# A change to a kernel

A Trainium2 kernel in Tile for eight cores. Each change is traced through the code before it is run; then its result is given, and at the end why.

## The inputs

From the reference program:

~~~python
D_MODEL = 1024
BATCH = 1
SEQ = 4096
DEPTH = 1
D_MIX = D_MODEL
D_POOL = D_MIX // 2
D_MLSTM = D_MIX - D_POOL
POOL_WINDOWS = (2, 4, 8, 16)
N_POOL_GROUPS = len(POOL_WINDOWS)
POOL_GROUP_DIM = D_POOL // N_POOL_GROUPS
N_HEADS = 4
HEAD_DIM = D_MLSTM // N_HEADS
CONV_WIDTH = 4
CHUNK = 128
EPS = 1e-6
OFF_U = 0
OFF_ZP = OFF_U + D_POOL
OFF_Q = OFF_ZP + D_POOL
OFF_K = OFF_Q + D_MLSTM
OFF_V = OFF_K + D_MLSTM
OFF_O = OFF_V + D_MLSTM
OFF_ZM = OFF_O + D_MLSTM
OFF_G = OFF_ZM + D_MLSTM
D_IN_PROJ = OFF_G + 2 * N_HEADS
kernel_name = "hymba_pool_mlstm_adaln_block"
_drawn_inputs = setup_float32
def setup_float32(seed: int = 0) -> dict:
    key = jax.random.key(0)
    ks = jax.random.split(key, 16)
    nrm = jax.random.normal
    f32 = jnp.float32
    x = nrm(ks[0], (BATCH, SEQ, D_MODEL), f32)
    c = nrm(ks[1], (BATCH, D_MODEL), f32)
    norm_g = 1.0 + 0.02 * nrm(ks[2], (DEPTH, D_MODEL), f32)
    w_ada = 0.5 * D_MODEL ** -0.5 * nrm(ks[3], (DEPTH, D_MODEL, 3 * D_MODEL), f32)
    b_ada = 0.01 * nrm(ks[4], (DEPTH, 3 * D_MODEL), f32)
    w_in = D_MODEL ** -0.5 * nrm(ks[5], (DEPTH, D_MODEL, D_IN_PROJ), f32)
    b_igate = 0.1 * nrm(ks[6], (DEPTH, N_HEADS), f32)
    b_fgate = jnp.linspace(3.0, 6.0, N_HEADS, dtype=f32)[None, :] + 0.1 * nrm(ks[7], (DEPTH, N_HEADS), f32)
    b_gates = jnp.concatenate([b_igate, b_fgate], axis=-1)
    conv_w = 0.5 * nrm(ks[8], (DEPTH, CONV_WIDTH, 2 * D_MLSTM), f32)
    conv_b = 0.02 * nrm(ks[9], (DEPTH, 2 * D_MLSTM), f32)
    w_pool = POOL_GROUP_DIM ** -0.5 * nrm(ks[10], (DEPTH, N_POOL_GROUPS, POOL_GROUP_DIM, POOL_GROUP_DIM), f32)
    ls_pool = 1.0 + 0.1 * nrm(ks[11], (DEPTH, D_POOL), f32)
    mh_norm_g = 1.0 + 0.02 * nrm(ks[12], (DEPTH, D_MLSTM), f32)
    w_out = D_MIX ** -0.5 * nrm(ks[13], (DEPTH, D_MIX, D_MODEL), f32)
    final_g = 1.0 + 0.02 * nrm(ks[14], (D_MODEL,), f32)
    return {"x": x, "c": c, "norm_g": norm_g, "w_ada": w_ada, "b_ada": b_ada,
            "w_in": w_in, "b_gates": b_gates, "conv_w": conv_w, "conv_b": conv_b,
            "w_pool": w_pool, "ls_pool": ls_pool, "mh_norm_g": mh_norm_g,
            "w_out": w_out, "final_g": final_g}
def setup_float32(seed=0):
    import zlib
    import numpy as np
    out = dict(_drawn_inputs(seed))
    spreads = {}
    factors = {'norm_g': 8.0,
     'b_ada': 8.0,
     'conv_b': 64.0,
     'ls_pool': 3.945,
     'mh_norm_g': 64.0,
     'final_g': 8.827,
     'conv_w': 3.968}
    for name, (base, spread) in spreads.items():
        noise = np.random.default_rng([zlib.crc32(name.encode()), seed]).standard_normal(out[name].shape)
        drawn = base * np.exp(spread * noise) if base else spread * noise
        out[name] = __import__('jax').numpy.asarray(drawn.astype(out[name].dtype))
    for name, factor in factors.items():
        out[name] = (out[name] * factor).astype(out[name].dtype)
    return out
def setup_inputs():
    return {k: jnp.asarray(v).astype(jnp.bfloat16) for k, v in setup_float32(0).items()}
~~~

## The kernel

This version passes the check below. Parts that the changes do not touch are left out, as marked.

~~~python
import numpy as np
import ml_dtypes
import concourse.bass as bass
from concourse import mybir
from concourse.replica_groups import get_cc_xor_peer_info
F32 = mybir.dt.float32
BF = mybir.dt.bfloat16
AF = mybir.ActivationFunctionType
ALU = mybir.AluOpType
GROUPS = [list(range(8))]
D = 1024
NT = 256
HALO = 16
NH = NT + HALO
EPS = 1e-6
KAPPA = 1.0 / float(np.sqrt(128.0))
OFF = {"u": 0, "zp": 512, "q": 1024, "k": 1536, "v": 2048, "o": 2560, "zm": 3072, "g": 3584}
C_FLAG, C_INV, C_OA, C_OB, C_N = 0, 1, 65, 81, 97
def input_shard_spec():
    ax = ("core_a", "core_b", "hbm")
    return {"w_ada": (None, None, ax), "b_ada": (None, ax)}
def _core_table():
    t = np.zeros((8, 128, C_N), np.float32)
    for r in range(8):
        t[r, :, C_FLAG] = 0.0 if r == 0 else 1.0
        for g in range(4):
            w = 2 ** (g + 1)
            pos = np.arange(1, 17) if r == 0 else np.full(16, 100)
            t[r, :, C_INV + 16 * g:C_INV + 16 * (g + 1)] = 1.0 / np.minimum(pos, w)
        t[r, :, C_OA + r] = 1.0
        t[r, :, C_OB + 8 + r] = 1.0
    return t
def kernel(tc, ins, outs):
    nc = tc.nc
    from contextlib import ExitStack
    with ExitStack() as st:
        cst = st.enter_context(tc.tile_pool(name="cst", bufs=1))
        wk = st.enter_context(tc.tile_pool(name="wk", bufs=2))
        psum = st.enter_context(tc.tile_pool(name="ps", bufs=1, space=bass.MemoryType.PSUM))
        _body(tc, nc, ins, outs, cst, wk, psum, st)
def _body(tc, nc, ins, outs, cst, wk, psum, st):
    setup_cm = tc.tile_pool(name='setup', bufs=1)
    stp = setup_cm.__enter__()
    pid = nc.sync.partition_id()
    x, out = ins["x"], outs[0]
    identb_d = nc.inline_tensor(np.eye(128, dtype=ml_dtypes.bfloat16), name="identb")
    identf_d = nc.inline_tensor(np.eye(128, dtype=np.float32), name="identf")
# ... lines 48 to 67 left out
    def after(inst, prev, sync=True):
        cls = mybir.DependencyClass.Sync if sync else mybir.DependencyClass.NoSync
        tc.add_manual_dep(inst.ins, prev.ins.name, mybir.DependencyInfo(cls, mybir.DependencyReason.DATA), reason="order")
        return inst
    ssx = stp.tile([128, 5], F32, name="ssx")
    nc.vector.memset(ssx[:], 1.0)
    epst = cst.tile([128, 2], F32, name="epst")
    nc.vector.memset(epst[:], EPS)
    mhalf = cst.tile([128, 8], F32, name="mhalf")
    nc.gpsimd.memset(mhalf[:], -0.5)
    prm_r = stp.tile([64, 128], BF, name="prm_r")
    nc.sync.dma_start(out=prm_r[0:8, :], in_=ins["c"][0, :].rearrange("(k p) -> k p", p=128))
    identb = cst.tile([128, 128], BF, name="identb_s")
    nc.scalar.dma_start(out=identb[:], in_=identb_d[:])
    wada = stp.tile([128, 8, 384], BF, name="wada")
    nc.sync.dma_start(out=wada[:], in_=ins["w_ada"][0].rearrange("(k p) c -> p k c", p=128))
    bada = stp.tile([1, 384], BF, name="bada")
    nc.scalar.dma_start(out=bada[:], in_=ins["b_ada"][:, :])
    xt = cst.tile([128, 4, D], BF, name="xt")
    xh = stp.tile([32, D], BF, name="xh")
# ... lines 88 to 98 left out
    ct = cst.tile([128, C_N], F32, name="ct")
    nc.sync.dma_start(out=ct[:], in_=ct_d[bass.ds(pid, 1), :, :].rearrange("o p c -> p (o c)"))
    identf = stp.tile([128, 128], F32, name="identf_s")
    nc.sync.dma_start(out=identf[:], in_=identf_d[:])
    bg = stp.tile([36, 1], BF, name="bg")
# ... lines 104 to 106 left out
    wgr = stp.tile([128, 8, 8], BF, name="w_gr")
    nc.sync.dma_start(out=wgr[:], in_=wv[:, :, OFF["g"]:OFF["g"] + 8])
    wg = stp.tile([128, 8, 64], BF, name="w_g")
    nc.vector.memset(wg[:], 0.0)
    g3 = cst.tile([96, 2, NT], BF, name="g3")
    nc.vector.memset(g3[:], 0.0)
    mn3 = stp.tile([96, 32], BF, name="mn3")
    nc.vector.memset(mn3[:], 0.0)
    rows = stp.tile([36, 2, NT], F32, name="rows")
    nc.vector.memset(rows[:], 0.0)
    lneps = cst.tile([128, 1], F32, name="lneps")
    nc.vector.memset(lneps[:], float(np.log(EPS)))
    ones = stp.tile([4, NT], F32, name="ones")
    nc.vector.memset(ones[:], 1.0)
    def ps_pj(shape, dt=F32):
        return psum.tile(shape, dt, name="pj", tag="pj", bufs=3)
    def ps_tr(shape, dt=BF):
        return psum.tile(shape, dt, name="tr", tag="tr", bufs=1)
    def ps_sd(shape, dt=F32):
        return psum.tile(shape, dt, name="sd", tag="sd", bufs=2)
    def ps_nm(shape, dt=F32):
        return psum.tile(shape, dt, name="nm", tag="nm", bufs=2)
    mm = nc.tensor.matmul
    junk = stp.tile([128, D], BF, name="junk")
    junkd = stp.tile([128, D], BF, name="junkd")
    def square_dve(c):
        nc.vector.scalar_tensor_tensor(out=junkd[:], in0=xt[:, c, :], scalar=1.0, in1=xt[:, c, :], op0=ALU.mult, op1=ALU.mult,
                                       accum_out=ssx[:, c:c + 1])
# ... lines 135 to 137 left out
    with tc.high_priority():
        pt = ps_tr([128, 64])
        nc.tensor.transpose(pt[:, 0:8], prm_r[0:8, :], identb[0:8, 0:8])
        ccol = stp.tile([128, 8], F32, name="ccol")
        nc.vector.tensor_copy(ccol[:], pt[:, 0:8])
        scb = stp.tile([128, 8], BF, name="scb")
# ... lines 144 to 147 left out
        modrow = stp.tile([1, 384], F32, name="modrow")
        modrow_i = nc.vector.tensor_add(modrow[:], mps[:], bada[:])
        modall = stp.tile([8, 384], F32, name="modall")
        with tc.collective(replica_groups=GROUPS, shared_outs=[modall[:]], sems=1) as cc:
            inc = cc.remote_dma_broadcast_einops(modall[:], modrow[:], remote_sem=cc.sems[0],
                                                 repeat="R p c -> S (R p) c")
            cc.wait_inc(cc.sems[0], inc, acquire=[modall[:]])
            mod_trigger = cc.last_trigger
    pieces = []
    win = {}
    def wload(dst, src):
        i = nc.sync.dma_start(out=dst, in_=src)
        after(i, pieces[-2] if len(pieces) >= 2 else mod_trigger)
        pieces.append(i)
    wpool = cst.tile([128, 4, 128], BF, name="wpool")
    gsel_s = stp.tile([8, 3, 128], BF, name="gsel_s")
    fgb = cst.tile([128, D], BF, name="fgb")
    selneg = cst.tile([128, 4, 128], BF, name="selneg_s")
    self_s = stp.tile([4, 4, 128], F32, name="self_s")
    cmask = cst.tile([128, 128], BF, name="cmask_s")
    wmask = stp.tile([128, 2, 128], BF, name="wmask_s")
    for nm in ("k", "v", "q", "u", "zp", "zm", "o"):
        win[nm] = cst.tile([128, 8, 512], BF, name=f"w_{nm}", tag=f"w_{nm}")
# ... lines 171 to 179 left out
    wo = cst.tile([128, 8, D], BF, name="wo")
# ... lines 181 to 183 left out
    rsx = cst.tile([128, 5], F32, name="rsx")
    xn = stp.tile([128, 4, D], BF, name="xn")
    prm = cst.tile([128, 64], F32, name="prm")
    modc = cst.tile([128, 8, 3], F32, name="modc")
    mcf = modc[:].rearrange("p r j -> p (r j)")
    s1 = cst.tile([128, 8], F32, name="s1")
    hM = cst.tile([128, 8, 2 * NH], BF, name="hM")
    hMp = hM[:].rearrange("p k (a c) -> p k a c", a=2)
    hh = stp.tile([128, 8, 2, HALO], F32, name="hh")
    after(nc.scalar.activation(epst[:, 1:2], epst[:, 1:2], AF.Sqrt), silu_c, sync=False)
    def xnorm(c):
        n = 32 if c == 4 else 128
        src = xh[:] if c == 4 else xt[:, c, :]
        if c in (0, 4, 2):
            nc.scalar.activation(junk[0:n, :], src, AF.Square, accum_out=ssx[0:n, c:c + 1])
        elif c == 3:
            square_dve(3)
        nc.scalar.activation(rsx[0:n, c:c + 1], ssx[0:n, c:c + 1], AF.Sqrt, scale=1.0 / D, bias=epst[0:n, 0:1])
        nc.vector.reciprocal(rsx[0:n, c:c + 1], rsx[0:n, c:c + 1])
        nc.vector.tensor_scalar(out=xh[:] if c == 4 else xn[:, c, :], in0=src, scalar1=rsx[0:n, c:c + 1], scalar2=None, op0=ALU.mult)
    tph = ps_tr([128, 8, 32])
    xps = [ps_pj([128, 4, NT], BF), ps_pj([128, 4, NT], BF), ps_pj([128, 4, NT], BF), ps_sd([128, 4, NT], BF)]
    def xpose(c):
        p, i = c // 2, c % 2
        for k in range(8):
            nc.tensor.transpose(xps[2 * p + k // 4][:, k % 4, i * 128:(i + 1) * 128], xn[:, c, k * 128:(k + 1) * 128], identb[:])
    def modulate(p):
        for k in range(8):
            src = xps[2 * p + k // 4][:, k % 4, :]
            if k in (2, 4, 7):
                nc.scalar.activation(hMp[:, k, p, HALO:NH], src, AF.Identity, scale=s1[:, k:k + 1], bias=mcf[:, k:k + 1])
            else:
                nc.vector.tensor_scalar(out=hMp[:, k, p, HALO:NH], in0=src, scalar1=s1[:, k:k + 1], scalar2=mcf[:, k:k + 1],
                                        op0=ALU.mult, op1=ALU.add)
# ... lines 218 to 247 left out
    bgf = stp.tile([36, 1], F32, name="bgf")
    nc.gpsimd.tensor_copy(bgf[0:4, :], bg[0:4, :])
    nc.gpsimd.tensor_scalar(out=bgf[32:36, :], in0=bg[32:36, :], scalar1=-1.0, scalar2=None, op0=ALU.mult)
    sc = cst.tile([128, 8], F32, name="sc")
    nc.gpsimd.tensor_copy(sc[:, 0:4], prm[:, 24:28])
    nc.gpsimd.tensor_scalar(out=sc[:, 4:8], in0=prm[:, 28:32], scalar1=0.5, scalar2=None, op0=ALU.mult)
    last_mm = [None]
    def proj_ch(nm, b, p, lo=0):
        ps = ps_pj([128, NH])
        for k in range(8):
            last_mm[0] = mm(ps[:, lo:NH], win[nm][:, k, b * 128:(b + 1) * 128], hMp[:, k, p, lo:NH], start=(k == 0), stop=(k == 7))
        return ps
    def proj_tok(nm, tt, p):
        ps = ps_pj([128, 512])
        for k in range(8):
            last_mm[0] = mm(ps[:], hMp[:, k, p, HALO + tt * 128:HALO + (tt + 1) * 128], win[nm][:, k, :], start=(k == 0), stop=(k == 7))
        return ps
    def silu_done(i):
        if exp_gate[0] is not None:
            after(i, exp_gate[0], sync=False)
        last_silu[0] = i
    def conv_silu(ps, cb, dst, dve=False):
        acc = wk.tile([128, NT], F32, name="cacc", tag="cacc", bufs=6)
        if dve:
            nc.vector.tensor_scalar(out=acc[:], in0=ps[:, HALO:NH], scalar1=prm[:, 56 + cb:57 + cb], scalar2=prm[:, 16 + cb:17 + cb],
                                    op0=ALU.mult, op1=ALU.add)
        else:
            nc.scalar.activation(acc[:], ps[:, HALO:NH], AF.Identity, scale=prm[:, 32 + 24 + cb:33 + 24 + cb], bias=prm[:, 16 + cb:17 + cb])
        for j in (2, 1, 0):
            nc.vector.scalar_tensor_tensor(out=acc[:], in0=ps[:, HALO - 3 + j:NH - 3 + j], scalar=prm[:, 32 + 8 * j + cb:33 + 8 * j + cb],
                                           in1=acc[:], op0=ALU.mult, op1=ALU.add)
        i = nc.scalar.activation(dst, acc[:], AF.Silu)
        silu_done(i)
    last_silu = [None]
    exp_gate = [None]
    S = [dict() for _ in range(2)]
    gateb = [None]
    late = None
    def POOL(p):
        return cst if p == 0 else late
    def init(p):
        s = S[p]
        s["kT"] = POOL(p).tile([128, 4, NT], BF, name=f"kT{p}")
        s["qT"] = POOL(p).tile([128, 4, NT], BF, name=f"qT{p}")
        s["v1"] = POOL(p).tile([128, 2, 4, 130], BF, name=f"v1{p}")
        nc.gpsimd.memset(s["v1"][:, :, :, 128:130], 1.0)
        s["mixT"] = POOL(p).tile([128, 8, NT], BF, name=f"mixT{p}")
        s["og"] = POOL(p).tile([128, 2, 512], BF, name=f"og{p}")
        s["P"] = POOL(p).tile([128, 4, 384], BF, name=f"P{p}")
        s["cin"] = POOL(p).tile([128, 4, 129], BF, name=f"cin{p}")
        s["sl"] = cst.tile([128, 4, 129], BF, name=f"sl{p}")
        s["qt"] = s["qT"]
        s["yo"] = []
    def K(p, b):
        conv_silu(proj_ch("k", b, p, HALO - 4), 4 + b, S[p]["kT"][:, b, :], dve=(p == 1))
    def Q(p, b):
        conv_silu(proj_ch("q", b, p, HALO - 4), b, S[p]["qT"][:, b, :])
    def V(p, tt):
        ps = proj_tok("v", tt, p)
        dst, src = S[p]["v1"][:, tt, :, 0:128], ps[:].rearrange("p (h v) -> p h v", h=4)
        if p == 0:
            nc.scalar.copy(dst, src)
        else:
            nc.vector.tensor_copy(dst, src)
    def U(p, g):
        pu = proj_ch("u", g, p)
        u = wk.tile([128, NH], F32, name="u", tag="u", bufs=2)
        nc.scalar.copy(u[:], pu[:, 0:NH])
        cur, lo = u, 0
        for lev in range(g + 1):
            sh = 1 << lev
            nxt = wk.tile([128, NH], F32, name="ul", tag="ul", bufs=3)
            nlo = lo + sh
            S[p]["last_u"] = nc.gpsimd.tensor_tensor(out=nxt[:, nlo:NH], in0=cur[:, nlo:NH], in1=cur[:, nlo - sh:NH - sh], op=ALU.add)
            cur, lo = nxt, nlo
        pl = wk.tile([128, NT], BF, name="pl", tag="pl", bufs=4)
        iw = 1.0 / (2 << g)
        nc.vector.scalar_tensor_tensor(out=pl[:], in0=cur[:, HALO:NH], scalar=iw, in1=u[:, HALO:NH], op0=ALU.mult, op1=ALU.subtract)
        if p == 0:
            t16 = wk.tile([128, 16], F32, name="t16")
            nc.vector.tensor_mul(t16[:], cur[:, HALO:HALO + 16], ct[:, C_INV + 16 * g:C_INV + 16 * (g + 1)])
            nc.vector.tensor_sub(pl[:, 0:16], t16[:], u[:, HALO:HALO + 16])
        S[p][f"pl{g}"] = pl
    def ZP(p, g):
        pz = proj_ch("zp", g, p, HALO)
        zs = wk.tile([128, NT], BF, name="zs", tag="zs", bufs=4)
        silu_done(nc.scalar.activation(zs[:], pz[:, HALO:NH], AF.Silu))
        S[p][f"zs{g}"] = zs
    def PB(p, g):
        py = ps_sd([128, NT])
        mm(py[:], wpool[:, g, :], S[p][f"pl{g}"][:], start=True, stop=True)
        nc.vector.scalar_tensor_tensor(out=S[p]["mixT"][:, g, :], in0=py[:], scalar=sc[:, g:g + 1], in1=S[p][f"zs{g}"][:],
                                       op0=ALU.mult, op1=ALU.mult)
    def Z(p, tt):
        pz = proj_tok("zm", tt, p)
        t1 = wk.tile([128, 512], BF, name="ot1", tag="ot1", bufs=2)
        silu_done(nc.scalar.activation(t1[:], pz[:], AF.Silu))
        S[p][f"t1{tt}"] = t1
    def O(p, tt):
        po = proj_tok("o", tt, p)
        th2 = wk.tile([128, 512], BF, name="oth", tag="oth", bufs=2)
        silu_done(nc.scalar.activation(th2[:], po[:], AF.Tanh, scale=0.5))
        nc.vector.scalar_tensor_tensor(out=S[p]["og"][:, tt, :], in0=th2[:], scalar=1.0, in1=S[p][f"t1{tt}"][:], op0=ALU.add, op1=ALU.mult)
    def fold():
        for k in range(8):
            for n in range(2):
                sl = slice(n * 512, (n + 1) * 512)
                f = nc.gpsimd.tensor_tensor(out=wo[:, k, sl], in0=wo[:, k, sl], in1=gateb[0][:, sl], op=ALU.mult)
                if k == 0 and n == 0:
                    after(f, S[0]["last_u"], sync=False)
    def a2a(dst, src):
        with tc.collective(replica_groups=GROUPS, shared_outs=[dst[:]], sems=1) as cc:
            inc = cc.remote_dma_broadcast_einops(dst[:].rearrange("p h v -> p (h v)"), src[:].rearrange("p h v -> p (h v)"),
                                                 remote_sem=cc.sems[0], rearrange="R (S p) c -> S (R p) c", sizes={"S": 8})
            cc.wait_inc(cc.sems[0], inc, acquire=[dst[:]])
            return cc.last_trigger
    def ST(p):
        s = S[p]
        vw = cst.tile([128, 2, 4, 130], BF, name="vw")
        for tt in range(2):
            for h in range(4):
                nc.vector.tensor_scalar(out=vw[:, tt, h, :], in0=s["v1"][:, tt, h, :],
                                        scalar1=wse[:, 2 * p + tt, h:h + 1], scalar2=None, op0=ALU.mult)
        kt = wk.tile([128, 2, 4, 128], BF, name="ktok", tag="ktok", bufs=1)
        for tt in range(2):
            tp = ps_tr([128, 4, 128])
            for h in range(4):
                nc.tensor.transpose(tp[:, h, :], s["kT"][:, h, tt * 128:(tt + 1) * 128], identb[:])
            nc.vector.tensor_copy(kt[:, tt], tp[:])
        cs = cst.tile([128, 4, 129], BF, name="cs")
        for hp in range(2):
            ps = ps_nm([128, 2, 129])
            for hh_ in range(2):
                h = 2 * hp + hh_
                for tt in range(2):
                    mm(ps[:, hh_, :], kt[:, tt, h, :], vw[:, tt, h, 0:129], start=(tt == 0), stop=(tt == 1))
            nc.vector.tensor_copy(cs[:, 2 * hp:2 * hp + 2, :], ps[:])
        with tc.high_priority():
            a2a(s["sl"], cs)
    def CB(p):
        s = S[p]
        cc_ = cst.tile([128, 4, 129], BF, name="ccomb")
        terms = [(WC[0], S[0]["sl"])] if p == 0 else [(WC[1], S[0]["sl"]), (WC[2], s["sl"])]
        for hp in range(2):
            ps = ps_nm([128, 2, 129])
            for hh_ in range(2):
                h = 2 * hp + hh_
                for n, (W, sl) in enumerate(terms):
                    mm(ps[:, hh_, :], W[:, h, :], sl[:, h, :], start=(n == 0), stop=(n == len(terms) - 1))
            nc.vector.tensor_copy(cc_[:, 2 * hp:2 * hp + 2, :], ps[:])
        with tc.high_priority():
            s["trig"] = a2a(s["cin"], cc_)
    def DEC(p, h):
        dp = ps_sd([128, 3, 128])
        mm(dp[:, 0:2, :], selneg[0:96, h, :], g3[:, p, :].rearrange("k (a c) -> k a c", a=2), start=True, stop=False)
        mm(dp[:, 2, :], selneg[0:96, h, :], g3[:, p, 128:256], start=False, stop=False)
        mm(dp[:, 0:3:2, :], identb[:], cmask[:].unsqueeze(1).to_broadcast([128, 2, 128]), start=False, stop=True)
        E = S[p]["P"][:, h, :]
        after(nc.scalar.activation(E[:, 0:256], dp[:, 0:2, :].rearrange("p a c -> p (a c)"), AF.Exp, bias=cols[:, 2 * p, h:h + 1]),
              pre_exp, sync=False)
        exp_gate[0] = nc.scalar.activation(E[:, 256:384], dp[:, 2, :], AF.Exp, bias=cols[:, 2 * p + 1, h:h + 1])
    def SC(p, h):
        s = S[p]
        bq = ps_sd([128, NT])
        mm(bq[:], selneg[0:4, h, :], er[:, p, :], start=True, stop=True)
        sp = ps_sd([128, 384])
        mm(sp[:, 0:256], s["kT"][:, h, 0:128], s["qT"][:, h, :], start=True, stop=True)
        mm(sp[:, 256:384], s["kT"][:, h, 128:256], s["qT"][:, h, 128:256], start=True, stop=True)
        nc.vector.scalar_tensor_tensor(out=s["P"][:, h, :], in0=sp[:], scalar=KAPPA, in1=s["P"][:, h, :], op0=ALU.mult, op1=ALU.mult)
        nc.vector.scalar_tensor_tensor(out=s["qt"][:, h, :], in0=s["qT"][:, h, :], scalar=-KAPPA, in1=bq[:], op0=ALU.mult, op1=ALU.mult)
    def NM(p, tt):
        s = S[p]
        mp = wk.tile([128, 4, 128], BF, name="mp", tag="mp", bufs=2)
        ssq = wk.tile([128, 4], F32, name="ssq")
        dd = wk.tile([128, 4], F32, name="dd")
        nps = []
        for hp in range(2):
            ps = ps_nm([128, 2, 129]) if tt == 0 else ps_sd([128, 2, 129])
            nps.append(ps)
            for hh_ in range(2):
                h = 2 * hp + hh_
                blk = [(0, tt * 128)] if tt == 0 else [(0, 128), (1, 256)]
                for n, (sb, c0) in enumerate(blk):
                    mm(ps[:, hh_, :], s["P"][:, h, c0:c0 + 128], s["v1"][:, sb, h, 0:129], start=(n == 0), stop=False)
                mm(ps[:, hh_, :], s["qt"][:, h, tt * 128:(tt + 1) * 128], s["cin"][:, h, :], start=False, stop=True)
        for hp in range(2):
            for hh_ in range(2):
                h = 2 * hp + hh_
                jk = wk.tile([128, 128], BF, name="jk")
                nc.scalar.activation(jk[:], nps[hp][:, hh_, 0:128], AF.Square, accum_out=ssq[:, h:h + 1])
            nc.scalar.activation(dd[:, 2 * hp:2 * hp + 2], nps[hp][:, :, 128], AF.Square, scale=EPS ** 0.5)
        nc.vector.tensor_max(dd[:], dd[:], e3[:, 2 * p + tt, :])
        nc.vector.scalar_tensor_tensor(out=ssq[:], in0=ssq[:], scalar=1.0 / 128, in1=dd[:], op0=ALU.mult, op1=ALU.add)
        rs = wk.tile([128, 4], F32, name="rs")
        nc.vector.tensor_scalar(out=ssq[:], in0=ssq[:], scalar1=1e-36, scalar2=None, op0=ALU.add)
        nc.gpsimd.tensor_tensor(out=rs[:], in0=ssq[:], in1=mhalf[:, 0:4], op=ALU.pow)
        for h in range(4):
            nc.vector.scalar_tensor_tensor(out=mp[:, h, :], in0=nps[h // 2][:, h % 2, 0:128], scalar=rs[:, h:h + 1],
                                           in1=s["og"][:, tt, h * 128:(h + 1) * 128], op0=ALU.mult, op1=ALU.mult)
        s[f"mp{tt}"] = mp
    def T(p, tt):
        s = S[p]
        tp = ps_tr([128, 4, 128])
        for h in range(4):
            nc.tensor.transpose(tp[:, h, :], s[f"mp{tt}"][:, h, :], identb[:])
        for h in range(4):
            nc.scalar.activation(s["mixT"][:, 4 + h, tt * 128:(tt + 1) * 128], tp[:, h, :], AF.Copy, scale=sc[:, 4 + h:5 + h])
    def PR(p, tt, prev=None):
        s = S[p]
        i = 2 * p + tt
        y = wk.tile([128, D], F32, name="y", tag="y", bufs=1)
        yf = wk.tile([128, D], F32, name="yf", tag="yf", bufs=1)
        yss = wk.tile([128, 3], F32, name="yss")
        jk2 = wk.tile([128, 512], BF, name="jk2", bufs=1)
        yo = late.tile([128, D], BF, name=f"yo{tt}", tag=f"yo{tt}", bufs=1)
        hs = [slice(0, 512), slice(512, 1024)]
        pss = [ps_pj([128, 512]) for _ in range(2)]
        for n, half in ((0, 0), (1, 0), (0, 1), (1, 1)):
            for ch in range(4 * half, 4 * half + 4):
                mm(pss[n][:], s["mixT"][:, ch, tt * 128:(tt + 1) * 128], wo[:, ch, hs[n]], start=(ch == 0), stop=(ch == 7))
        for n in range(2):
            ad = nc.vector.tensor_add(y[:, hs[n]], pss[n][:], xt[:, i, hs[n]])
            sq = nc.scalar.activation(jk2[:], y[:, hs[n]], AF.Square, accum_out=yss[:, n:n + 1])
            if n == 0 and prev is not None:
                after(ad, prev[0], sync=False)
                after(sq, prev[1], sync=False)
        for n in range(2):
            nc.vector.tensor_mul(yf[:, hs[n]], y[:, hs[n]], fgb[:, hs[n]])
        yr = wk.tile([128, 2], F32, name="yr")
        if p == 0:
            nc.vector.tensor_scalar(out=yr[:, 0:1], in0=yss[:, 0:1], scalar1=yss[:, 1:2], scalar2=1.0 / D, op0=ALU.add, op1=ALU.mult)
            nc.vector.tensor_scalar(out=yr[:, 0:1], in0=yr[:, 0:1], scalar1=EPS, scalar2=None, op0=ALU.add)
            nc.gpsimd.tensor_tensor(out=yr[:, 1:2], in0=yr[:, 0:1], in1=mhalf[:, 0:1], op=ALU.pow)
        else:
            nc.vector.tensor_add(yss[:, 2:3], yss[:, 0:1], yss[:, 1:2])
            after(nc.scalar.activation(yr[:, 0:1], yss[:, 2:3], AF.Sqrt, scale=1.0 / D, bias=epst[:, 0:1]), last_silu[0], sync=False)
            nc.vector.reciprocal(yr[:, 1:2], yr[:, 0:1])
        a = nc.vector.tensor_scalar(out=yo[:, hs[0]], in0=yf[:, hs[0]], scalar1=yr[:, 1:2], scalar2=None, op0=ALU.mult)
        b = nc.scalar.activation(yo[:, hs[1]], yf[:, hs[1]], AF.Copy, scale=yr[:, 1:2])
        s["yo"].append(yo)
        return a, b
    outv = out[0].rearrange("(p r t q) d -> p t q r d", p=2, r=8, t=2, q=128)
    ARM_ENG = [mybir.EngineType.Pool, mybir.EngineType.SP]
    SG = ((1, 2, 3), (4, 5), (6, 7))
    arrive = [sum(bin(get_cc_xor_peer_info(r, r).peer_dma_mask).count("1") for r in g) for g in SG]
    def recv_tiles(p):
        if p == 0:
            g = S[0]["gat"]
            return [[g[:, tt, 0:3, :], g[:, tt, 3:5, :], g[:, tt, 5:7, :]] for tt in range(2)]
        t = {nm: cst.tile([128, 4, D], BF, name=f"gb{nm}", tag=f"w_{nm}") for nm in ("k", "v", "q", "o")}
        return [[t[a][:, 0:3, :], t[b][:, 0:2, :], t[b][:, 2:4, :]] for a, b in (("k", "v"), ("q", "o"))]
    def send_out(p, hold=None, body=None):
        rt = recv_tiles(p)
        shared = [S[0]["gat"][:]] if p == 0 else [g for tt in range(2) for g in rt[tt]]
        with tc.collective(replica_groups=GROUPS, shared_outs=shared, sems=6, alternate_barrier_sems=True, stream="o") as cc:
            if hold is not None:
                tc.add_manual_dep(cc.barrier_signals[0], hold.ins.name,
                                  mybir.DependencyInfo(mybir.DependencyClass.NoSync, mybir.DependencyReason.DATA), reason="order")
            if body is not None:
                body()
            cc.wait_entry_barrier(synchronizes=shared)
            for arm in tc.SwitchCoreId(ARM_ENG, n=128):
                r = arm.logical % 8
                for tt in range(2):
                    yo = S[p]["yo"][tt]
                    if r == 0:
                        nc.sync.dma_start(out=outv[p, tt][:, 0], in_=yo[:])
                        for gi_, gr in enumerate(SG):
                            cc.wait_inc(cc.sems[3 * tt + gi_], arrive[gi_], acquire=[rt[tt][gi_]])
                            nc.sync.dma_start(out=outv[p, tt][:, gr[0]:gr[-1] + 1], in_=rt[tt][gi_])
                    else:
                        pr = get_cc_xor_peer_info(arm.logical, r)
                        gi_ = [n for n, gr in enumerate(SG) if r in gr][0]
                        cc.remote_dma(rt[tt][gi_][:, r - SG[gi_][0], :], yo[:], remote_sem=cc.sems[3 * tt + gi_], pid=pr.peer_pid,
                                      routing_id=pr.peer_routing_id, dma_engine_mask=pr.peer_dma_mask)
    init(0)
    K(0, 0)
    K(0, 1)
    hp = tc.high_priority()
    hp.__enter__()
    gps = ps_sd([64, 2, NT])
    for k in range(8):
        mm(gps[:], wg[:, k, :], hMp[:, k, :, HALO:NH], start=(k == 0), stop=(k == 7))
    gi, gf = gps[0:4], gps[32:36]
    lf = stp.tile([4, 2, NT], F32, name="lf")
    nc.scalar.activation(lf[:], gf, AF.Softplus, scale=-1.0, bias=bgf[32:36, 0:1])
    bc = stp.tile([4, 2, NT], F32, name="bc")
    av = rows[0:4]
    gl = stp.tile([4, 2, NT], F32, name="gl")
    for p in range(2):
        nc.vector.tensor_tensor_scan(bc[:, p, :], ones[:], lf[:, p, :], 0.0, ALU.mult, ALU.subtract)
    nc.vector.scalar_tensor_tensor(out=av, in0=gi, scalar=bgf[0:4, 0:1], in1=bc[:], op0=ALU.add, op1=ALU.subtract)
    for p in range(2):
        nc.vector.tensor_tensor_scan(gl[:, p, :], ones[:], av[:, p, :], -1e30, ALU.mult, ALU.max)
    gs = stp.tile([4, 2, 2], F32, name="gs")
    nc.vector.tensor_copy(gs[:, :, 0:1], bc[:, :, NT - 1:NT])
    nc.vector.tensor_copy(gs[:, :, 1:2], gl[:, :, NT - 1:NT])
    ga = stp.tile([4, 8, 4], F32, name="ga")
# ... lines 546 to 548 left out
        cc.wait_inc(cc.sems[0], inc, acquire=[ga[:]])
        gate_trigger = cc.last_trigger
    hp.__exit__(None, None, None)
    K(0, 2)
    V(0, 0)
    K(0, 3)
    V(0, 1)
    Q(0, 0)
    U(0, 0)
    Q(0, 1)
    U(0, 1)
    Q(0, 2)
    U(0, 2)
    Q(0, 3)
    U(0, 3)
    ZP(0, 0)
    Z(0, 0)
    ZP(0, 1)
    O(0, 0)
    ZP(0, 2)
    PB(0, 0)
    Z(0, 1)
    PB(0, 1)
    ZP(0, 3)
    PB(0, 2)
    O(0, 1)
    PB(0, 3)
    modb = stp.tile([8, 384], BF, name="modb")
    nc.vector.tensor_copy(modb[:], modall[:])
    gateb[0] = cst.tile([128, D], BF, name="gateb")
    pos = 0
    for i, (c0, c1) in enumerate(((128, 384), (0, 384), (0, 384))):
        gp = ps_pj([128, 384])
        mm(gp[:, 0:c1 - c0], gsel_s[:, i, :], modb[:, c0:c1], start=True, stop=True)
        nc.scalar.copy(gateb[0][:, pos:pos + c1 - c0], gp[:, 0:c1 - c0])
        pos += c1 - c0
    hp = tc.high_priority()
    hp.__enter__()
    pre_exp = last_silu[0]
    for p in range(2):
        nc.vector.tensor_scalar(out=rows[32:36, p, :], in0=av[:, p, :], scalar1=gl[:, p, NT - 1:NT], scalar2=None, op0=ALU.subtract)
    gv = ga[:].rearrange("h r (p b) -> h p r b", b=2)
    Bv = stp.tile([4, 16], F32, name="Bv")
    nc.vector.tensor_copy(Bv[:].rearrange("h (p r) -> h p r", p=2), gv[:, :, :, 0])
    cB = stp.tile([4, 16], F32, name="cB")
    nc.vector.tensor_tensor_scan(cB[:], ones[:, 0:16], Bv[:], 0.0, ALU.mult, ALU.add)
    cBx = stp.tile([4, 16], F32, name="cBx")
    nc.vector.tensor_sub(cBx[:], cB[:], Bv[:])
    MN = stp.tile([4, 33], F32, name="MN")
    X = MN[:, 17:33]
# ... lines 599 to 602 left out
    own = stp.tile([4, 4], F32, name="own")
    tmp16 = stp.tile([4, 16], F32, name="tmp16")
    mcs = stp.tile([4, 16], F32, name="mcs")
# ... lines 606 to 609 left out
    gg = gl
# ... lines 611 to 615 left out
    g3m = stp.tile([4, 2, NT], BF, name="g3m")
# ... lines 617 to 619 left out
    mnw = stp.tile([4, 32], F32, name="mnw")
    mnb = stp.tile([4, 32], BF, name="mnb")
# ... lines 622 to 628 left out
    rowe = stp.tile([4, 2, NT], F32, name="rowe")
    nc.vector.tensor_add(rowe[:], bc[:], gg[:])
    xe = stp.tile([96, 2, 8, 16], BF, name="xe")
    nc.vector.tensor_copy(xe[:], mn3[:, 16:32].rearrange("k (p r) -> k p r", p=2).unsqueeze(3).to_broadcast([96, 2, 8, 16]))
    hp.__exit__(None, None, None)
    cols = cst.tile([128, 4, 64], F32, name="cols")
    cp = ps_tr([128, 4, 36], F32)
    for i in range(4):
        nc.tensor.transpose(cp[:, i, :], rows[:, i // 2, (i % 2) * 128:(i % 2 + 1) * 128], identf[0:36, 0:36])
    nc.vector.tensor_copy(cols[:, :, 0:36], cp[:])
    wse = cst.tile([128, 4, 4], F32, name="wse")
    after(nc.scalar.activation(wse[:], cols[:, :, 32:36], AF.Exp), pre_exp, sync=False)
    er = cst.tile([4, 2, NT], BF, name="er")
    for p in range(2):
        after(nc.scalar.activation(er[:, p, :], gg[:, p, :], AF.Exp, scale=-1.0, bias=own[:, p:p + 1]), pre_exp, sync=False)
    e3 = cst.tile([128, 4, 4], F32, name="e3")
    ce = ps_tr([128, 4, 4], F32)
    for i in range(4):
        nc.tensor.transpose(ce[:, i, :], rowe[:, i // 2, (i % 2) * 128:(i % 2 + 1) * 128], identf[0:4, 0:4])
    nc.vector.tensor_scalar(out=e3[:], in0=ce[:], scalar1=-43.0, scalar2=None, op0=ALU.max)
    after(nc.scalar.activation(e3[:], e3[:], AF.Exp, scale=-2.0, bias=lneps[:]), pre_exp, sync=False)
    WC = []
    for n, (ps_, pd, mk) in enumerate(((0, 0, 1), (0, 1, 0), (1, 1, 1))):
        wp = ps_sd([128, 4, 128])
        mm(wp[:], xe[:, ps_].rearrange("k r d -> k (r d)"), selneg[0:96], start=True, stop=False)
        mm(wp[:], identb[:], wmask[:, mk, :].unsqueeze(1).to_broadcast([128, 4, 128]), start=False, stop=False)
        for h in range(4):
            mm(wp[:, h, :].rearrange("p (r d) -> p r d", d=16), selneg[0:96, h, :],
               mn3[:, 8 * pd:8 * pd + 8].unsqueeze(2).to_broadcast([96, 8, 16]), start=False, stop=(h == 3))
        W = cst.tile([128, 4, 128], BF, name=f"WC{n}")
        after(nc.scalar.activation(W[:], wp[:], AF.Exp), pre_exp, sync=False)
        WC.append(W)
    setup_cm.__exit__(None, None, None)
    late = st.enter_context(tc.tile_pool(name="late", bufs=1))
    S[0]["gat"] = late.tile([128, 2, 7, D], BF, name="gat")
    init(1)
    fold()
    DEC(0, 0)
    DEC(0, 1)
    K(1, 0)
    DEC(0, 2)
    K(1, 1)
    DEC(0, 3)
    ST(0)
    K(1, 2)
    DEC(1, 0)
    K(1, 3)
    DEC(1, 1)
    V(1, 0)
    DEC(1, 2)
    V(1, 1)
    DEC(1, 3)
    SC(0, 0)
    SC(0, 1)
    U(1, 0)
    SC(0, 2)
    SC(0, 3)
    U(1, 1)
    CB(0)
    U(1, 2)
    U(1, 3)
    ST(1)
    Q(1, 0)
    Q(1, 1)
    Q(1, 2)
    Q(1, 3)
    NM(0, 0)
    ZP(1, 0)
    ZP(1, 1)
    NM(0, 1)
    CB(1)
    ZP(1, 2)
    ZP(1, 3)
    T(0, 0)
    PR(0, 0)
    for h in range(4):
        SC(1, h)
    T(0, 1)
    PR(0, 1)
    for g in range(4):
        PB(1, g)
    Z(1, 0)
    O(1, 0)
    pe_order.__exit__(None, None, None)
    send_out(0, S[1]["trig"])
    pe_order = tc.manual_schedule(engines={mybir.EngineType.PE})
    pe_order.__enter__()
    NM(1, 0)
    Z(1, 1)
    O(1, 1)
    NM(1, 1)
    T(1, 0)
    def last_tiles():
        e = PR(1, 0)
        T(1, 1)
        PR(1, 1, e)
        pe_order.__exit__(None, None, None)
    send_out(1, None, last_tiles)
~~~

## The check

Each version is built for the chip and then run in the instruction-level simulator with its race detector on. The run must end, and the outputs must be finite and agree with the reference within bounds. A version can fail by a data race, a semaphore race, a deadlock, NaN or inf, wrong values, a read of memory that it has not written, or a refusal by the build. The simulator fills memory that was never written with NaN and refuses most reads of bytes that still belong to an earlier tile. Tile gives a tile its slot at its first write; tiles of one tag take their slots in the order in which the code first writes them, while other ready work may be reordered; a deadlock over slots is found when the kernel is built. The race detector takes semaphore waits and drains, with what follows from them, as order. Queue order serves between TensorE's matmuls and transposes, except in the row-tile case below; on another engine it does not order a compute instruction's write after an earlier compute instruction's read, whatever the distance. It also counts as data races, when nothing orders them, two engines on one PSUM bank and 32-partition quadrant, reads included; two matmuls from different row tiles of one tiling mode into one bank and quadrant; and two Pool instructions in which different Q7 cores both read or both write the same 16 partitions, the cores being counted from each operand's start partition. A wait on an engine's compute instruction covers its earlier compute instructions. Most reads of SBUF or PSUM bytes last written under another tensor's name are refused, padding included.

## Change 1, to the kernel above

~~~diff
--- before.py
+++ after.py
@@ -262,11 +262,20 @@
         for k in range(8):
             last_mm[0] = mm(ps[:], hMp[:, k, p, HALO + tt * 128:HALO + (tt + 1) * 128], win[nm][:, k, :], start=(k == 0), stop=(k == 7))
         return ps
-    def silu_done(i):
-        if exp_gate[0] is not None:
-            after(i, exp_gate[0], sync=False)
-        last_silu[0] = i
-    def conv_silu(ps, cb, dst, dve=False):
+    silus, exps, softplus = [], [], [None]
+    def silu(*a, **k):
+        i = nc.scalar.activation(*a, **k)
+        if exps:
+            after(i, exps[-1], sync=False)
+        elif softplus[0] is not None:
+            after(i, softplus[0], sync=False)
+        silus.append(i)
+    def exp(*a, **k):
+        i = nc.scalar.activation(*a, **k)
+        for j in (exps[-1:] or silus):
+            after(i, j, sync=False)
+        exps.append(i)
+    def conv(ps, cb, dve=False):
         acc = wk.tile([128, NT], F32, name="cacc", tag="cacc", bufs=6)
         if dve:
             nc.vector.tensor_scalar(out=acc[:], in0=ps[:, HALO:NH], scalar1=prm[:, 56 + cb:57 + cb], scalar2=prm[:, 16 + cb:17 + cb],
@@ -276,10 +285,7 @@
         for j in (2, 1, 0):
             nc.vector.scalar_tensor_tensor(out=acc[:], in0=ps[:, HALO - 3 + j:NH - 3 + j], scalar=prm[:, 32 + 8 * j + cb:33 + 8 * j + cb],
                                            in1=acc[:], op0=ALU.mult, op1=ALU.add)
-        i = nc.scalar.activation(dst, acc[:], AF.Silu)
-        silu_done(i)
-    last_silu = [None]
-    exp_gate = [None]
+        return acc
     S = [dict() for _ in range(2)]
     gateb = [None]
     late = None
@@ -299,9 +305,12 @@
         s["qt"] = s["qT"]
         s["yo"] = []
     def K(p, b):
-        conv_silu(proj_ch("k", b, p, HALO - 4), 4 + b, S[p]["kT"][:, b, :], dve=(p == 1))
+        S[p][f"ka{b}"] = conv(proj_ch("k", b, p, HALO - 4), 4 + b, dve=(p == 1))
+    def KS(p, b):
+        silu(S[p]["kT"][:, b, :], S[p][f"ka{b}"][:], AF.Silu)
     def Q(p, b):
-        conv_silu(proj_ch("q", b, p, HALO - 4), b, S[p]["qT"][:, b, :])
+        acc = conv(proj_ch("q", b, p, HALO - 4), b)
+        silu(S[p]["qT"][:, b, :], acc[:], AF.Silu)
     def V(p, tt):
         ps = proj_tok("v", tt, p)
         dst, src = S[p]["v1"][:, tt, :, 0:128], ps[:].rearrange("p (h v) -> p h v", h=4)
@@ -331,7 +340,7 @@
     def ZP(p, g):
         pz = proj_ch("zp", g, p, HALO)
         zs = wk.tile([128, NT], BF, name="zs", tag="zs", bufs=4)
-        silu_done(nc.scalar.activation(zs[:], pz[:, HALO:NH], AF.Silu))
+        silu(zs[:], pz[:, HALO:NH], AF.Silu)
         S[p][f"zs{g}"] = zs
     def PB(p, g):
         py = ps_sd([128, NT])
@@ -341,12 +350,12 @@
     def Z(p, tt):
         pz = proj_tok("zm", tt, p)
         t1 = wk.tile([128, 512], BF, name="ot1", tag="ot1", bufs=2)
-        silu_done(nc.scalar.activation(t1[:], pz[:], AF.Silu))
+        silu(t1[:], pz[:], AF.Silu)
         S[p][f"t1{tt}"] = t1
     def O(p, tt):
         po = proj_tok("o", tt, p)
         th2 = wk.tile([128, 512], BF, name="oth", tag="oth", bufs=2)
-        silu_done(nc.scalar.activation(th2[:], po[:], AF.Tanh, scale=0.5))
+        silu(th2[:], po[:], AF.Tanh, scale=0.5)
         nc.vector.scalar_tensor_tensor(out=S[p]["og"][:, tt, :], in0=th2[:], scalar=1.0, in1=S[p][f"t1{tt}"][:], op0=ALU.add, op1=ALU.mult)
     def fold():
         for k in range(8):
@@ -361,19 +370,22 @@
                                                  remote_sem=cc.sems[0], rearrange="R (S p) c -> S (R p) c", sizes={"S": 8})
             cc.wait_inc(cc.sems[0], inc, acquire=[dst[:]])
             return cc.last_trigger
+    def STA(p, tt):
+        s = S[p]
+        if tt == 0:
+            s["kt"] = wk.tile([128, 2, 4, 128], BF, name="ktok", tag="ktok", bufs=2)
+        tp = ps_tr([128, 4, 128])
+        for h in range(4):
+            nc.tensor.transpose(tp[:, h, :], s["kT"][:, h, tt * 128:(tt + 1) * 128], identb[:])
+        nc.vector.tensor_copy(s["kt"][:, tt], tp[:])
     def ST(p):
         s = S[p]
+        kt = s["kt"]
         vw = cst.tile([128, 2, 4, 130], BF, name="vw")
         for tt in range(2):
             for h in range(4):
                 nc.vector.tensor_scalar(out=vw[:, tt, h, :], in0=s["v1"][:, tt, h, :],
                                         scalar1=wse[:, 2 * p + tt, h:h + 1], scalar2=None, op0=ALU.mult)
-        kt = wk.tile([128, 2, 4, 128], BF, name="ktok", tag="ktok", bufs=1)
-        for tt in range(2):
-            tp = ps_tr([128, 4, 128])
-            for h in range(4):
-                nc.tensor.transpose(tp[:, h, :], s["kT"][:, h, tt * 128:(tt + 1) * 128], identb[:])
-            nc.vector.tensor_copy(kt[:, tt], tp[:])
         cs = cst.tile([128, 4, 129], BF, name="cs")
         for hp in range(2):
             ps = ps_nm([128, 2, 129])
@@ -403,9 +415,8 @@
         mm(dp[:, 2, :], selneg[0:96, h, :], g3[:, p, 128:256], start=False, stop=False)
         mm(dp[:, 0:3:2, :], identb[:], cmask[:].unsqueeze(1).to_broadcast([128, 2, 128]), start=False, stop=True)
         E = S[p]["P"][:, h, :]
-        after(nc.scalar.activation(E[:, 0:256], dp[:, 0:2, :].rearrange("p a c -> p (a c)"), AF.Exp, bias=cols[:, 2 * p, h:h + 1]),
-              pre_exp, sync=False)
-        exp_gate[0] = nc.scalar.activation(E[:, 256:384], dp[:, 2, :], AF.Exp, bias=cols[:, 2 * p + 1, h:h + 1])
+        exp(E[:, 0:256], dp[:, 0:2, :].rearrange("p a c -> p (a c)"), AF.Exp, bias=cols[:, 2 * p, h:h + 1])
+        exp(E[:, 256:384], dp[:, 2, :], AF.Exp, bias=cols[:, 2 * p + 1, h:h + 1])
     def SC(p, h):
         s = S[p]
         bq = ps_sd([128, NT])
@@ -438,18 +449,19 @@
             nc.scalar.activation(dd[:, 2 * hp:2 * hp + 2], nps[hp][:, :, 128], AF.Square, scale=EPS ** 0.5)
         nc.vector.tensor_max(dd[:], dd[:], e3[:, 2 * p + tt, :])
         nc.vector.scalar_tensor_tensor(out=ssq[:], in0=ssq[:], scalar=1.0 / 128, in1=dd[:], op0=ALU.mult, op1=ALU.add)
-        rs = wk.tile([128, 4], F32, name="rs")
+        rs = wk.tile([128, 4], F32, name="rs", bufs=4)
         nc.vector.tensor_scalar(out=ssq[:], in0=ssq[:], scalar1=1e-36, scalar2=None, op0=ALU.add)
         nc.gpsimd.tensor_tensor(out=rs[:], in0=ssq[:], in1=mhalf[:, 0:4], op=ALU.pow)
+        s[f"nm{tt}"] = (mp, nps, rs)
+    def T(p, tt):
+        s = S[p]
+        mp, nps, rs = s[f"nm{tt}"]
         for h in range(4):
             nc.vector.scalar_tensor_tensor(out=mp[:, h, :], in0=nps[h // 2][:, h % 2, 0:128], scalar=rs[:, h:h + 1],
                                            in1=s["og"][:, tt, h * 128:(h + 1) * 128], op0=ALU.mult, op1=ALU.mult)
-        s[f"mp{tt}"] = mp
-    def T(p, tt):
-        s = S[p]
         tp = ps_tr([128, 4, 128])
         for h in range(4):
-            nc.tensor.transpose(tp[:, h, :], s[f"mp{tt}"][:, h, :], identb[:])
+            nc.tensor.transpose(tp[:, h, :], mp[:, h, :], identb[:])
         for h in range(4):
             nc.scalar.activation(s["mixT"][:, 4 + h, tt * 128:(tt + 1) * 128], tp[:, h, :], AF.Copy, scale=sc[:, 4 + h:5 + h])
     def PR(p, tt, prev=None):
@@ -480,7 +492,7 @@
             nc.gpsimd.tensor_tensor(out=yr[:, 1:2], in0=yr[:, 0:1], in1=mhalf[:, 0:1], op=ALU.pow)
         else:
             nc.vector.tensor_add(yss[:, 2:3], yss[:, 0:1], yss[:, 1:2])
-            after(nc.scalar.activation(yr[:, 0:1], yss[:, 2:3], AF.Sqrt, scale=1.0 / D, bias=epst[:, 0:1]), last_silu[0], sync=False)
+            after(nc.scalar.activation(yr[:, 0:1], yss[:, 2:3], AF.Sqrt, scale=1.0 / D, bias=epst[:, 0:1]), silus[-1], sync=False)
             nc.vector.reciprocal(yr[:, 1:2], yr[:, 0:1])
         a = nc.vector.tensor_scalar(out=yo[:, hs[0]], in0=yf[:, hs[0]], scalar1=yr[:, 1:2], scalar2=None, op0=ALU.mult)
         b = nc.scalar.activation(yo[:, hs[1]], yf[:, hs[1]], AF.Copy, scale=yr[:, 1:2])
@@ -521,8 +533,8 @@
                         cc.remote_dma(rt[tt][gi_][:, r - SG[gi_][0], :], yo[:], remote_sem=cc.sems[3 * tt + gi_], pid=pr.peer_pid,
                                       routing_id=pr.peer_routing_id, dma_engine_mask=pr.peer_dma_mask)
     init(0)
-    K(0, 0)
-    K(0, 1)
+    K(0,0)
+    K(0,1)
     hp = tc.high_priority()
     hp.__enter__()
     gps = ps_sd([64, 2, NT])
@@ -530,7 +542,7 @@
         mm(gps[:], wg[:, k, :], hMp[:, k, :, HALO:NH], start=(k == 0), stop=(k == 7))
     gi, gf = gps[0:4], gps[32:36]
     lf = stp.tile([4, 2, NT], F32, name="lf")
-    nc.scalar.activation(lf[:], gf, AF.Softplus, scale=-1.0, bias=bgf[32:36, 0:1])
+    softplus[0] = nc.scalar.activation(lf[:], gf, AF.Softplus, scale=-1.0, bias=bgf[32:36, 0:1])
     bc = stp.tile([4, 2, NT], F32, name="bc")
     av = rows[0:4]
     gl = stp.tile([4, 2, NT], F32, name="gl")
@@ -549,42 +561,22 @@
         cc.wait_inc(cc.sems[0], inc, acquire=[ga[:]])
         gate_trigger = cc.last_trigger
     hp.__exit__(None, None, None)
-    K(0, 2)
-    V(0, 0)
-    K(0, 3)
-    V(0, 1)
-    Q(0, 0)
-    U(0, 0)
-    Q(0, 1)
-    U(0, 1)
-    Q(0, 2)
-    U(0, 2)
-    Q(0, 3)
-    U(0, 3)
-    ZP(0, 0)
-    Z(0, 0)
-    ZP(0, 1)
-    O(0, 0)
-    ZP(0, 2)
-    PB(0, 0)
-    Z(0, 1)
-    PB(0, 1)
-    ZP(0, 3)
-    PB(0, 2)
-    O(0, 1)
-    PB(0, 3)
-    modb = stp.tile([8, 384], BF, name="modb")
-    nc.vector.tensor_copy(modb[:], modall[:])
-    gateb[0] = cst.tile([128, D], BF, name="gateb")
-    pos = 0
-    for i, (c0, c1) in enumerate(((128, 384), (0, 384), (0, 384))):
-        gp = ps_pj([128, 384])
-        mm(gp[:, 0:c1 - c0], gsel_s[:, i, :], modb[:, c0:c1], start=True, stop=True)
-        nc.scalar.copy(gateb[0][:, pos:pos + c1 - c0], gp[:, 0:c1 - c0])
-        pos += c1 - c0
+    KS(0,0)
+    KS(0,1)
+    K(0,2)
+    KS(0,2)
+    V(0,0)
+    K(0,3)
+    KS(0,3)
+    V(0,1)
+    Q(0,0)
+    Q(0,1)
+    U(0,0)
+    Q(0,2)
+    U(0,1)
+    Q(0,3)
     hp = tc.high_priority()
     hp.__enter__()
-    pre_exp = last_silu[0]
     for p in range(2):
         nc.vector.tensor_scalar(out=rows[32:36, p, :], in0=av[:, p, :], scalar1=gl[:, p, NT - 1:NT], scalar2=None, op0=ALU.subtract)
     gv = ga[:].rearrange("h r (p b) -> h p r b", b=2)
@@ -631,22 +623,19 @@
     xe = stp.tile([96, 2, 8, 16], BF, name="xe")
     nc.vector.tensor_copy(xe[:], mn3[:, 16:32].rearrange("k (p r) -> k p r", p=2).unsqueeze(3).to_broadcast([96, 2, 8, 16]))
     hp.__exit__(None, None, None)
+    STA(0,0)
+    STA(0,1)
+    U(0,2)
     cols = cst.tile([128, 4, 64], F32, name="cols")
     cp = ps_tr([128, 4, 36], F32)
     for i in range(4):
         nc.tensor.transpose(cp[:, i, :], rows[:, i // 2, (i % 2) * 128:(i % 2 + 1) * 128], identf[0:36, 0:36])
     nc.vector.tensor_copy(cols[:, :, 0:36], cp[:])
     wse = cst.tile([128, 4, 4], F32, name="wse")
-    after(nc.scalar.activation(wse[:], cols[:, :, 32:36], AF.Exp), pre_exp, sync=False)
+    exp(wse[:], cols[:, :, 32:36], AF.Exp)
     er = cst.tile([4, 2, NT], BF, name="er")
     for p in range(2):
-        after(nc.scalar.activation(er[:, p, :], gg[:, p, :], AF.Exp, scale=-1.0, bias=own[:, p:p + 1]), pre_exp, sync=False)
-    e3 = cst.tile([128, 4, 4], F32, name="e3")
-    ce = ps_tr([128, 4, 4], F32)
-    for i in range(4):
-        nc.tensor.transpose(ce[:, i, :], rowe[:, i // 2, (i % 2) * 128:(i % 2 + 1) * 128], identf[0:4, 0:4])
-    nc.vector.tensor_scalar(out=e3[:], in0=ce[:], scalar1=-43.0, scalar2=None, op0=ALU.max)
-    after(nc.scalar.activation(e3[:], e3[:], AF.Exp, scale=-2.0, bias=lneps[:]), pre_exp, sync=False)
+        exp(er[:, p, :], gg[:, p, :], AF.Exp, scale=-1.0, bias=own[:, p:p + 1])
     WC = []
     for n, (ps_, pd, mk) in enumerate(((0, 0, 1), (0, 1, 0), (1, 1, 1))):
         wp = ps_sd([128, 4, 128])
@@ -656,70 +645,108 @@
             mm(wp[:, h, :].rearrange("p (r d) -> p r d", d=16), selneg[0:96, h, :],
                mn3[:, 8 * pd:8 * pd + 8].unsqueeze(2).to_broadcast([96, 8, 16]), start=False, stop=(h == 3))
         W = cst.tile([128, 4, 128], BF, name=f"WC{n}")
-        after(nc.scalar.activation(W[:], wp[:], AF.Exp), pre_exp, sync=False)
+        exp(W[:], wp[:], AF.Exp)
         WC.append(W)
+    e3 = cst.tile([128, 4, 4], F32, name="e3")
+    ce = ps_tr([128, 4, 4], F32)
+    for i in range(4):
+        nc.tensor.transpose(ce[:, i, :], rowe[:, i // 2, (i % 2) * 128:(i % 2 + 1) * 128], identf[0:4, 0:4])
+    nc.vector.tensor_scalar(out=e3[:], in0=ce[:], scalar1=-43.0, scalar2=None, op0=ALU.max)
+    exp(e3[:], e3[:], AF.Exp, scale=-2.0, bias=lneps[:])
+    modb = stp.tile([8, 384], BF, name="modb")
+    nc.vector.tensor_copy(modb[:], modall[:])
+    gateb[0] = cst.tile([128, D], BF, name="gateb")
+    pos = 0
+    for i, (c0, c1) in enumerate(((128, 384), (0, 384), (0, 384))):
+        gp = ps_pj([128, 384])
+        mm(gp[:, 0:c1 - c0], gsel_s[:, i, :], modb[:, c0:c1], start=True, stop=True)
+        nc.scalar.copy(gateb[0][:, pos:pos + c1 - c0], gp[:, 0:c1 - c0])
+        pos += c1 - c0
     setup_cm.__exit__(None, None, None)
     late = st.enter_context(tc.tile_pool(name="late", bufs=1))
     S[0]["gat"] = late.tile([128, 2, 7, D], BF, name="gat")
     init(1)
+    ST(0)
+    DEC(0,0)
+    U(0,3)
+    DEC(0,1)
+    DEC(0,2)
+    K(1,0)
+    DEC(0,3)
+    DEC(1,0)
+    K(1,1)
+    DEC(1,1)
+    DEC(1,2)
+    K(1,2)
+    DEC(1,3)
+    K(1,3)
+    KS(1,0)
+    KS(1,1)
+    KS(1,2)
+    KS(1,3)
+    V(1,0)
+    V(1,1)
     fold()
-    DEC(0, 0)
-    DEC(0, 1)
-    K(1, 0)
-    DEC(0, 2)
-    K(1, 1)
-    DEC(0, 3)
-    ST(0)
-    K(1, 2)
-    DEC(1, 0)
-    K(1, 3)
-    DEC(1, 1)
-    V(1, 0)
-    DEC(1, 2)
-    V(1, 1)
-    DEC(1, 3)
-    SC(0, 0)
-    SC(0, 1)
-    U(1, 0)
-    SC(0, 2)
-    SC(0, 3)
-    U(1, 1)
+    STA(1,0)
+    STA(1,1)
+    ZP(0,0)
     CB(0)
-    U(1, 2)
-    U(1, 3)
     ST(1)
-    Q(1, 0)
-    Q(1, 1)
-    Q(1, 2)
-    Q(1, 3)
-    NM(0, 0)
-    ZP(1, 0)
-    ZP(1, 1)
-    NM(0, 1)
+    ZP(0,1)
+    PB(0,0)
+    ZP(0,2)
+    PB(0,1)
+    ZP(0,3)
+    PB(0,2)
+    SC(0,0)
+    Z(0,0)
+    PB(0,3)
+    SC(0,1)
+    O(0,0)
+    SC(0,2)
+    Q(1,0)
+    SC(0,3)
+    Q(1,1)
     CB(1)
-    ZP(1, 2)
-    ZP(1, 3)
-    T(0, 0)
-    PR(0, 0)
-    for h in range(4):
-        SC(1, h)
-    T(0, 1)
-    PR(0, 1)
-    for g in range(4):
-        PB(1, g)
-    Z(1, 0)
-    O(1, 0)
+    U(1,0)
+    NM(0,0)
+    Z(0,1)
+    U(1,1)
+    O(0,1)
+    NM(0,1)
+    Q(1,2)
+    U(1,2)
+    T(0,0)
+    Q(1,3)
+    T(0,1)
+    PR(0,0)
+    U(1,3)
+    PR(0,1)
+    SC(1,0)
+    ZP(1,0)
+    SC(1,1)
+    ZP(1,1)
     pe_order.__exit__(None, None, None)
     send_out(0, S[1]["trig"])
     pe_order = tc.manual_schedule(engines={mybir.EngineType.PE})
     pe_order.__enter__()
-    NM(1, 0)
-    Z(1, 1)
-    O(1, 1)
-    NM(1, 1)
-    T(1, 0)
+    SC(1,2)
+    ZP(1,2)
+    SC(1,3)
+    ZP(1,3)
+    Z(1,0)
+    O(1,0)
+    PB(1,0)
+    NM(1,0)
+    PB(1,1)
+    PB(1,2)
+    PB(1,3)
+    T(1,0)
     def last_tiles():
         e = PR(1, 0)
+        NM(1, 1)
+        Z(1, 1)
+        O(1, 1)
         T(1, 1)
         PR(1, 1, e)
         pe_order.__exit__(None, None, None)
~~~

### Trace

**1. The diff in order.**
- `silu_done`, `last_silu`, `exp_gate` and `pre_exp` give way to `silu`, `exp` and the lists `silus`, `exps`, `softplus`: NoSync order on ScalarE.
- `conv_silu` becomes `conv`. `K` keeps its `cacc` tile (6 slots) until a new `KS`.
- `ZP`, `Z`, `O` use `silu`.
- `STA` splits the transposes of kT (tag `tr`) from `ST`; `ktok` goes from 1 to 2 buffers.
- `DEC` uses `exp`.
- `NM` stops after `rs` (now 4 buffers); the multiply into `mp` moves to `T`, so PSUM tiles `nps` live until `T`.
- `PR`'s Sqrt follows `silus[-1]`.
- The schedule of every stage changes. `gateb`, `e3` and their matmuls move; `NM(1,1)`, `Z(1,1)`, `O(1,1)` move into `last_tiles`.

**2. Names.** Do any printed uses of the removed names remain? `pre_exp` stood in `DEC`, `wse`, `er`, `e3`, `WC`, all replaced. `last_silu[0]` in `PR` is replaced. `softplus[0]` is assigned before the first `KS`. `s["kt"]` is set by `STA(p,0)` before `ST(p)`. `s["nm0"]` and `s["nm1"]` are set before each `T`. Lines left out could use the old names; the printed ones do not.

**3. ScalarE order: a cycle?** `KS(0,0)` follows Softplus, which reads `gps`, whose matmuls stand before it and need only hM and wg. No silu precedes Softplus in this list, so no edge goes back. The first `exp` (`wse`) follows eight silus: KS(0,0..3), Q(0,0..3). Their TensorE work is all before `STA(0,0)`. Later exps chain in code order: wse, er twice, WC0..2, e3, DEC(0,0)..DEC(1,3). KS(1,0) follows the second exp of DEC(1,3), and `DEC` reads no kT. The chain runs forward only.

**4. `cacc` slots.** Allocations are K(0,0..3) as 1-4, Q(0,0..3) as 5-8, K(1,0..3) as 9-12, Q(1,0..3) as 13-16. K(1,0) needs slot holder 3, freed by KS(0,2); K(1,3) needs holder 6, freed by Q(0,1)'s silu. Both precede the exps. Q(1,0) needs holder 7, Q(1,2) holder 9, freed by KS(1,0). No wait points forward.

**5. Late PSUM release.** NM(0,0) takes both `nm` slots, after CB(1) took and copied out its two. NM(0,1) takes both `sd` slots. Before T(0,1) TensorE runs Q(1,2), U(1,2), T(0,0), Q(1,3): tags `pj` and `tr`. SC(1,0), the next `sd` user, stands after T(0,1), whose multiply frees them. PR(0,0) uses `pj`. For p=1, NM(1,0) takes `nm`; PB(1,1..3) use `sd` and release on VectorE. NM(1,1) takes `sd`; only Z, O (`pj`) and T(1,1) (`tr`) come before its release. The multiply in T(0,0) needs og tile 0 from O(0,0), earlier; T(0,1) needs O(0,1), earlier; T(1,0) needs O(1,0), earlier; T(1,1) needs O(1,1), directly before. No slot is asked for while its holder waits on later TensorE work.

**6. `sd` and `tr` elsewhere.** `SC` takes `bq` and `sp`, both slots, and frees both with two VectorE instructions. PB(0,2) before SC(0,0) is freed once zs3's neighbour silu has run. `wp` three times over two slots is freed by `exp` in order. `tr`: STA(0,0), STA(0,1), cp, ce, STA(1,·), T: each is freed by a copy, max or activation that needs no later `tr` tile.

**7. Other rings.** `pl` has 4: U(0,0..3) fill it, U(1,0) needs PB(0,0), earlier. `zs` has 4: ZP(1,0) comes after all PB(0,g). `ot1` has 2: Z(1,0) needs O(0,0); Z(1,1) needs O(0,1). `ul` and `u` release within each `U` and its `pl` writes. `mp` has 2 and is first written in `T`, in the order T(0,0), T(0,1), T(1,0), T(1,1).

**8. Data before use.** STA(0,·) reads kT0 after KS(0,0..3) in the code. SC(1,h) reads qT1 after Q(1,h); SC(1,2) stands after Q(1,3). NM(0,0) reads P of all heads after SC(0,3), and cin0 after CB(0). NM(1,0) stands after SC(1,3) and CB(1). PR(0,0) reads mixT 0-3 after PB(0,3), and `wo` after `fold`, which sits after `gateb`. `last_u` is U(0,3)'s last add, set before `fold()`. `modb`, `gsel_s`, `rowe`, `own` from `setup` are all used before `setup_cm.__exit__`.

**9. Space.** `ktok` adds 2048 bytes and `rs` 32 (64 padded), so the printed pools are summed in bytes per partition. cst: 127052 (win 57344, wo 16384, hM 8704, xt 8192 lead). late: gat 28672, init(1) 16424, yo 4096, together 49192. wk: 35944 with both `ktok` buffers. The sum is 212188; rounding each tile to 32 bytes adds about 452, giving 212640. The Trainium skill's SBUF page leaves 224 − 16, about 208 KiB; take about 212,800. It fits with about 200 bytes. Tiles in lines left out could eat the margin; that is not visible.

**10. The moved `O(1,1)` and `w_o`.** `recv_tiles(1)` makes `gbo` with tag `w_o`, one slot, and the collective opens before `body()` runs `O(1,1)`, which still reads `win["o"]`. Can a peer overwrite weights, or can the build lock? The slot of `w_o` is released only after all its accessors, O(1,1) among them, so whatever claims `gbo` and tells peers it is ready follows O(1,1). Does O(1,1) need that claim in turn? It needs hM, `w_o`, a `pj` slot, an `oth` slot and `ot1`. Two of the `pj` slots are held by PR(1,0), freed by adds into `y`; `y` and `yf` need PR(0,1). None needs send_out(1)'s signal. The entry wait stands after `body()`. The claim is only later than before; no cycle shows.

**11. Collectives.** Order stays ST(0), CB(0), ST(1), CB(1), then the sends, on every core. `cs` and `ccomb` have one slot each and are rewritten after the earlier send. `S[1]["trig"]` exists before send_out(0). `prev` for PR(1,1) is still PR(1,0)'s pair.

**12. Operands.** The moved multiply has one PSUM tensor input, an SBUF pointer scalar `rs` and SBUF `og`. The Trainium skill's PSUM page allows one PSUM tensor input on VectorE. GpSimd still touches only SBUF in `pow`. `KS` reads fp32 SBUF and writes bf16 SBUF.

**13. Forecast.** The arithmetic is only moved, and no cycle of waits shows in the printed lines. The riskiest access is `O(1,1)` reading `w_o` inside the collective that reuses that slot; `gbo` with tag `w_o` cannot take the slot until that read is released. The remaining doubts are the space margin of some 200 bytes and that reuse, which would end as a build refusal or a deadlock. A pass is expected.

Verdict before the run: it passes the check (chance of passing: 70 in 100).

### Result

The version passed the check.

## Why change 1 passed

A near version read memory that it had not written, or went out of bounds:

~~~text
concourse.bass_interp.WorkerFailure: Worker process crashed during simulation: 1 (exit code 1), 2 (exit code 1), 3 (exit code 1), 4 (exit code 1), 5 (exit code 1), 6 (exit code 1), 7 (exit code 1), 8 (exit code 1)
Worker 1 raised RuntimeError: Attempt to read data for sbuf tensor og1_688 (id: 118) accessed memory that's potentially conflicting with
- gl_379 (line 547, id: 67)
- gs_385 (line 553, id: 68)
- ga_388 (line 556, id: 69)
~~~

From that version to this one:

~~~diff
--- before.py
+++ after.py
@@ -450,16 +450,17 @@
         nc.vector.tensor_max(dd[:], dd[:], e3[:, 2 * p + tt, :])
         nc.vector.scalar_tensor_tensor(out=ssq[:], in0=ssq[:], scalar=1.0 / 128, in1=dd[:], op0=ALU.mult, op1=ALU.add)
-        rs = wk.tile([128, 4], F32, name="rs")
+        rs = wk.tile([128, 4], F32, name="rs", bufs=4)
         nc.vector.tensor_scalar(out=ssq[:], in0=ssq[:], scalar1=1e-36, scalar2=None, op0=ALU.add)
         nc.gpsimd.tensor_tensor(out=rs[:], in0=ssq[:], in1=mhalf[:, 0:4], op=ALU.pow)
+        s[f"nm{tt}"] = (mp, nps, rs)
+    def T(p, tt):
+        s = S[p]
+        mp, nps, rs = s[f"nm{tt}"]
         for h in range(4):
             nc.vector.scalar_tensor_tensor(out=mp[:, h, :], in0=nps[h // 2][:, h % 2, 0:128], scalar=rs[:, h:h + 1],
                                            in1=s["og"][:, tt, h * 128:(h + 1) * 128], op0=ALU.mult, op1=ALU.mult)
-        s[f"mp{tt}"] = mp
-    def T(p, tt):
-        s = S[p]
         tp = ps_tr([128, 4, 128])
         for h in range(4):
-            nc.tensor.transpose(tp[:, h, :], s[f"mp{tt}"][:, h, :], identb[:])
+            nc.tensor.transpose(tp[:, h, :], mp[:, h, :], identb[:])
         for h in range(4):
             nc.scalar.activation(s["mixT"][:, 4 + h, tt * 128:(tt + 1) * 128], tp[:, h, :], AF.Copy, scale=sc[:, 4 + h:5 + h])
~~~

The easiest place to break is `last_tiles()`: it now emits `NM(1, 1)`, then `Z(1, 1)`, then `O(1, 1)`. `O(1, 1)` is the only writer of `og[:, 1, :]` for p = 1. A read written in the code ahead of that write gets no dependency on it.

In the near version the multiply with `in1=s["og"][:, tt, h * 128:(h + 1) * 128]` still stood in `NM`, so `NM(1, 1)` read the second half of `og1` before any write. `og1` comes from `late`, opened after `setup_cm.__exit__`, and the message reports `og1_688` conflicting with `gl`, `gs` and `ga`, all `stp` tiles. It names no instruction, but this multiply is the only reader of `og1` in the code, and `NM(1, 0)`, the other call that reads that tile, stands after `O(1, 0)`; so the refused read is the one in `NM(1, 1)`.

The passing version puts the multiply in `T`, and `T(1, 1)` follows `O(1, 1)`. `s[f"nm{tt}"] = (mp, nps, rs)` carries the PSUM tiles and `rs` across. The kernel before the change was protected by calling `O(1, 1)` before `NM(1, 1)`. The deciding rule is the check's refusal of bytes still belonging to an earlier tile, shown by the message; the order comes from the code.

On a chip. No chip run of this version is shown, and a pass in the simulator leaves that open.

The trace in hindsight. The forecast was right. Step 5 decided it: "T(1,1) needs O(1,1), directly before" is the line that keeps `og1` written before it is read, and the same step closes the longer hold on the `nm` and `sd` slots. Step 9's "roughly 40 KiB" for `setup` is low: its printed tiles sum to 45102 bytes, about 44 KiB, still less than the 49192 of `late`.

Step 9's printed pools recount to 127052 + 49192 + 35944 = 212188 bytes, but the margin rested on left-out lines and assumed rounding; the result settles that the build fits. Step 10 rested partly on a guess that the `w_o` claim waits for `O(1,1)`'s release; the result shows no build deadlock and no reported race there. Step 13 ranked that reuse as the riskiest access, while the near run's fault lay in `og1`.

To carry over. When a producer such as `O(1, 1)` is moved after a routine such as `NM(1, 1)`, check which reads inside that routine use the producer's tile, and that each now stands after the write in code order.
